# A change to a kernel

A Trainium2 kernel in raw Bass. Each change is traced through the code before it is run; then its result is given, and at the end why.

## The inputs

From the reference program:

~~~python
D_MODEL = 1024
BATCH = 1
SEQ = 2048
DEPTH = 1
HEAD_DIM = 64
N_HEADS_A = 8
N_HEADS_B = 8
WIDTH_A = N_HEADS_A * HEAD_DIM
WIDTH_B = N_HEADS_B * HEAD_DIM
MIX_WIDTH = WIDTH_A + WIDTH_B
IN_SIZES = (WIDTH_A, WIDTH_A, WIDTH_A, WIDTH_B, WIDTH_B, WIDTH_B, MIX_WIDTH)
IN_COLS = sum(IN_SIZES)
DILATED_CONFIGS = ((128, 1), (512, 4), (2048, 16))
BLK = 128
N_BUCKETS = 32
MAX_DISTANCE = 2048
LN_EPS = 1e-5
DEEPNORM_ALPHA = (2.0 * DEPTH) ** 0.25
DEEPNORM_BETA = (8.0 * DEPTH) ** -0.25
kernel_name = "hybrid_dilated_stickbreaking_deepnorm"
_drawn_inputs = setup_inputs
def setup_inputs(seed: int = 0) -> dict:
    key = jax.random.key(seed)
    ks = jax.random.split(key, 10)
    x = jax.random.normal(ks[0], (BATCH, SEQ, D_MODEL), jnp.float32)
    ln0_g = 1.0 + 0.02 * jax.random.normal(ks[1], (D_MODEL,), jnp.float32)
    ln0_b = 0.02 * jax.random.normal(ks[2], (D_MODEL,), jnp.float32)
    col_scale = np.ones((IN_COLS,), np.float32)
    offs = np.concatenate([[0], np.cumsum(IN_SIZES)])
    col_scale[offs[2]:offs[3]] = DEEPNORM_BETA
    col_scale[offs[5]:offs[6]] = DEEPNORM_BETA
    w_in = (jax.random.normal(ks[3], (DEPTH, D_MODEL, IN_COLS), jnp.float32)
            * (D_MODEL ** -0.5) * jnp.asarray(col_scale))
    w_out = (jax.random.normal(ks[4], (DEPTH, MIX_WIDTH, D_MODEL), jnp.float32)
             * (MIX_WIDTH ** -0.5) * DEEPNORM_BETA)
    b_out = 0.02 * jax.random.normal(ks[5], (DEPTH, D_MODEL), jnp.float32)
    ln_g = 1.0 + 0.02 * jax.random.normal(ks[6], (DEPTH, D_MODEL), jnp.float32)
    ln_b = 0.02 * jax.random.normal(ks[7], (DEPTH, D_MODEL), jnp.float32)
    rel_bias = 0.5 * jax.random.normal(ks[8], (N_BUCKETS, N_HEADS_A), jnp.float32)
    return {"x": x, "ln0_g": ln0_g, "ln0_b": ln0_b, "w_in": w_in, "w_out": w_out,
            "b_out": b_out, "ln_g": ln_g, "ln_b": ln_b, "rel_bias": rel_bias}
def setup_inputs(seed=0):
    import zlib
    import numpy as np
    out = dict(_drawn_inputs(seed))
    spreads = {}
    factors = {'ln0_b': 2.73, 'b_out': 3.228, 'ln_g': 2.74, 'ln_b': 2.868, 'rel_bias': 8.0}
    for name, (base, spread) in spreads.items():
        noise = np.random.default_rng([zlib.crc32(name.encode()), seed]).standard_normal(out[name].shape)
        drawn = base * np.exp(spread * noise) if base else spread * noise
        out[name] = __import__('jax').numpy.asarray(drawn.astype(out[name].dtype))
    for name, factor in factors.items():
        out[name] = (out[name] * factor).astype(out[name].dtype)
    return out
~~~

## The kernel

This version passes the check below. Parts that the changes do not touch are left out, as marked.

~~~python
from contextlib import ExitStack
import numpy as np
import concourse.bass as bass
from concourse import mybir
F32 = mybir.dt.float32
F32R = mybir.dt.float32r
ALU = mybir.AluOpType
ACT = mybir.ActivationFunctionType
T = 2048
D = 1024
DH = 64
HEADS = 8
WIDTH = HEADS * DH
IN_COLS = 6 * WIDTH + 2 * WIDTH
GATE_COL = 6 * WIDTH
P = 128
KD = D // P
TB = T // P
CH = 512
NCH = T // CH
QB = CH // P
# ... lines 22 to 62 left out
class Memory:
    def __init__(self, nc, stack):
        self.nc, self.stack = nc, stack
        self.semaphores = []
    def sb(self, name, shape, dtype=F32):
        return self.stack.enter_context(self.nc.sbuf_tensor(name, shape, dtype))
    def ps(self, name, shape=(P, CH)):
        return self.stack.enter_context(self.nc.psum_tensor(name, list(shape), F32))
    def ring(self, name, n, shape, dtype=F32):
        return [self.sb(f"{name}{i}", shape, dtype) for i in range(n)]
    def banks(self, name, n):
        return [self.ps(f"{name}{i}") for i in range(n)]
    def sems(self, name, n):
        return [self.sem(f"{name}{i}") for i in range(n)]
    def sem(self, name):
        self.semaphores.append(self.stack.enter_context(self.nc.semaphore(name)))
        return self.semaphores[-1]
SEGMENTS = (("qk", 3 * WIDTH, 2 * WIDTH, 8), ("vb", 5 * WIDTH, 0, 4), ("va", 2 * WIDTH, 0, 4),
            ("gate", GATE_COL + WIDTH, WIDTH, 4), ("qk", 0, 0, 8), ("gate", GATE_COL, 0, 4))
TILES = [(kind, row + P * j, j) for kind, _, row, tiles in SEGMENTS for j in range(tiles)]
# ... lines 83 to 89 stand in the diff
    X_SLOTS, W_SLOTS, ST_SLOTS, ACC_SLOTS, T_SLOTS, V_SLOTS = 8, 3, 2, 4, 2, 2
# ... lines 91 to 97 stand in the diff
    V_INDEX = {}
    for n, kind in enumerate(KIND):
        if kind in ("vb", "va"):
# ... lines 101 to 103 left out
    VB_FIRST = next(n for n, kind in enumerate(KIND) if kind == "vb")
    VB_LAST = max(n for n, kind in enumerate(KIND) if kind == "vb")
    def stored_by(n):
        return 16 * sum(STORES[KIND[i]] for i in range(n % ST_SLOTS, n + 1, ST_SLOTS))
    def of_kind(n, kinds):
        return sum(k in kinds for k in KIND[:n + 1])
    with ExitStack() as stack:
        m = Memory(nc, stack)
        x_sb = m.ring("x_sb", X_SLOTS, [P, D])
# ... lines 113 to 131 left out
        x_loaded = m.sems("x_loaded", X_SLOTS)
# ... lines 133 to 135 left out
                                                    m.sem("rstd_done"))
        xh_done, tp_done = m.sem("xh_done"), m.sem("tp_done")
        shift_step, shift_done, x_first_done = m.sem("shift_step"), m.sem("shift_done"), m.sem("x_first_done")
# ... lines 139 to 146 stand in the diff
        vt_done, tin_done, vtp_done = m.sem("vt_done"), m.sem("tin_done"), m.sem("vtp_done")
        vend_done, vend_stored = m.sem("vend_done"), m.sem("vend_stored")
        st_stored = m.sems("st_stored", ST_SLOTS)
# ... lines 150 to 153 left out
        def held_by(n):
            if n < MAIN:
                return n - len(first_acc) if n >= len(first_acc) else None
# ... lines 157 to 164 stand in the diff
            return w_raw[:]
        def store(sp, n):
            t, ch = GROUPS[n]
            kind, row, j = TILES[t]
            cols = slice(ch * CH, (ch + 1) * CH)
            sp.wait_ge(second_done, n + 1)
            done = st_stored[n % ST_SLOTS]
            hi, lo = st[n % ST_SLOTS][:, 0:CH], st[n % ST_SLOTS][:, CH:2 * CH]
            if kind == "qk":
                sp.dma_start(qk_hi_d[row:row + P, cols], hi).then_inc(done, 16)
                sp.dma_start(qk_lo_d[row:row + P, cols], lo).then_inc(done, 16)
            elif kind == "gate":
                sp.dma_start(gate_d[row:row + P, cols], lo).then_inc(done, 16)
            elif kind == "vb":
                sp.dma_start(dv_d[cols, 2 * j:2 * j + 2, :].rearrange("(b p) h x -> p b (h x)", p=P),
                             st[n % ST_SLOTS][:].rearrange("p (b y) -> p b y", b=QB)).then_inc(done, 16)
            else:
                src = hi.rearrange("p (b x) -> p b x", b=QB)
                for dst in (va_d[0][j, :, ch * QB:(ch + 1) * QB, :],
                            va_d[1][j, :, ch, :].rearrange("(b p) x -> p b x", p=P),
                            va_d[2][j, cols, :].rearrange("(b p) x -> p b x", p=P)):
                    sp.dma_start(dst, src).then_inc(done, 16)
        def close(sp):
            for n in range(len(GROUPS) - LEFT, len(GROUPS)):
                store(sp, n)
        def settle(sp):
            for slot in range(ST_SLOTS):
# ... lines 192 to 199 stand in the diff
                if n >= X_SLOTS:
                    sp.wait_ge(tp_done, KD * ((n - X_SLOTS) // QB + 1))
                sp.dma_start(x_sb[n % X_SLOTS][:], x[n * P:(n + 1) * P, :]) \
                    .then_inc(x_loaded[n % X_SLOTS], 16)
            def load_w(t):
                if t >= LEAD:
# ... lines 206 to 221 stand in the diff
                    sp.dma_start(h_d[i, part], h[2 + i][:].bitcast(F32)).then_inc(h_stored, 16)
            for n in range(4):
# ... lines 224 to 228 left out
            sp.wait_ge(w_split, 2)
            load_x(6)
            sp.wait_ge(w_split, 3)
# ... lines 232 to 241 left out
            for n in range(MAIN, len(GROUPS) - LEFT + 1):
                t, ch = GROUPS[n]
                if n == MAIN:
# ... lines 245 to 247 left out
                    for c in range(3):
                        sp.dma_start(x_sb[c][0:N_BUCKETS + 1, 0:TOE], onehot[:, c * TOE:(c + 1) * TOE]) \
                            .then_inc(toe_loaded, 16)
                if ch == 1 and t + 1 < W_TILES:
                    load_w(t + 1)
                if n > MAIN:
# ... lines 254 to 264 stand in the diff
        @block.gpsimd
        def _(pool):
# ... lines 267 to 269 left out
            pool.memset(ident[:], 0.0).then_inc(ident_step, 1)
# ... lines 271 to 274 left out
            for n in range(TB):
# ... lines 276 to 278 left out
                if n < QB:
                    pool.tensor_scalar(shift[:, n:n + 1], mv[:, n, 0:1], -1.0, None, ALU.mult).then_inc(shift_step, 1)
# ... lines 281 to 289 left out
            for c in range(3):
                pool.dma_start(toe_d[c], x_sb[3 + c][0:HEADS, 0:TOE]).then_inc(toe_sent, 16)
        @block.tensor
        def _(pe):
# ... lines 294 to 312 left out
            def wait_acc(n):
# ... lines 314 to 317 left out
                else:
                    pe.wait_ge(second_done, n + 1)
            def transpose_values(n):
# ... lines 321 to 324 left out
                if v >= V_SLOTS:
                    pe.wait_ge(second_done, V_GROUPS[v - V_SLOTS] + 1)
# ... lines 327 to 362 left out
        def _(act):
# ... lines 364 to 374 left out
            def normed(s):
# ... lines 376 to 380 left out
                act.activation(h_hi[g][:, k, :], tp[s % T_SLOTS][:], ACT.Copy).then_inc(hi_done, 1)
            def first(n):
                kind = KIND[n]
                if n >= ST_SLOTS:
                    act.wait_ge(st_stored[n % ST_SLOTS], stored_by(n - ST_SLOTS))
                if kind in ("vb", "va"):
# ... lines 387 to 394 left out
                    act.activation(dst[:, :, 0:DH], src, ACT.Copy).then_inc(first_done, 1)
# ... lines 396 to 398 left out
                if kind == "qk":
                    act.activation(hi.bitcast(F32R), acc_of(n)[:], ACT.Copy).then_inc(first_done, 1)
# ... lines 401 to 431 left out
            for n in range(MAIN, len(GROUPS)):
# ... lines 433 to 441 left out
                if n == MAIN + 3:
                    act.wait_ge(toe_mm, 3)
# ... lines 444 to 453 stand in the diff
                dve.wait_ge(x_loaded[n % X_SLOTS], 16 * (n // X_SLOTS + 1))
                for half in range(2):
                    last = dve.bn_stats(stats[n % 2][:, 6 * half:6 * half + 6],
                                        x_sb[n % X_SLOTS][:, half * CH:(half + 1) * CH])
                last.then_inc(stats_done, 1)
                dve.wait_ge(stats_done, n + 1)
                dve.bn_aggr(mv[:, n, :], stats[n % 2][:]).then_inc(mv_done, 1)
            def normalise(n):
                dve.wait_ge(rstd_done, n + 1)
                dve.tensor_scalar(x_sb[n % X_SLOTS][:], x_sb[n % X_SLOTS][:], mv[:, n, 0:1],
                                  rstd[:, n:n + 1], ALU.subtract, ALU.mult).then_inc(xh_done, 1)
            def low_w(t):
                dve.wait_ge(w_hi_done, t + 1)
                dve.tensor_tensor(w_lo[w_slot(t)][:], raw_of(t), w_hi[w_slot(t)][:].bitcast(F32),
                                  ALU.subtract).then_inc(w_split, 1)
            def low_h(s):
                g, k = divmod(s, KD)
                dve.wait_ge(hi_done, s + 1)
                dve.tensor_tensor(h_lo[g][:, k, :], tp[s % T_SLOTS][:], h_hi[g][:, k, :].bitcast(F32),
                                  ALU.subtract).then_inc(lo_done, 1)
            def second(n):
                kind = KIND[n]
                dve.wait_ge(first_done, n + 1)
                if kind in ("vb", "va"):
                    v = V_INDEX[n]
                    if kind == "va":
                        dve.tensor_copy(st[n % ST_SLOTS][:, CH // 2:CH], vtp[v % V_SLOTS][:, CH // 2:CH]) \
                            .then_inc(second_done, 1)
# ... lines 482 to 484 left out
                    dve.tensor_tensor(dst[:, :, DH:2 * DH].bitcast(F32R), src, dst[:, :, 0:DH],
                                      ALU.subtract).then_inc(second_done, 1)
# ... lines 487 to 492 left out
                last.then_inc(second_done, 1)
            def out_of_acc(n):
# ... lines 495 to 509 left out
                else:
                    dve.tensor_tensor(tin[v % 2][:], vt[v % 2][:, 0:CH], a[:], ALU.subtract).then_inc(tin_done, 1)
# ... lines 512 to 530 left out
            for n in range(MAIN, len(GROUPS)):
                t, ch = GROUPS[n]
                if ch == 2 and t + 1 < W_TILES:
                    low_w(t + 1)
                if n in V_INDEX:
                    out_of_acc(n)
                if n - 1 in V_INDEX:
# ... lines 538 to 557 stand in the diff
        self.banks, self.results = banks, results
        self.values = values
class HeadTiles:
    QK_LOADS = 5
    FIRST_LOADS = 2 * QK_LOADS
    def __init__(self, nc, stack, h_hi, h_lo, h_last):
        m = Memory(nc, stack)
        hi, lo = h_hi[:].rearrange("p k c -> p (k c)"), h_lo[:].rearrange("p k c -> p (k c)")
        last = h_last[:].rearrange("p k c -> p (k c)")
        self.q_hi_res, self.q_lo_res = {2: last[:, 0:T]}, {2: last[:, T:2 * T]}
        self.first_ordered = m.sem("a_first_ordered")
        self.k_both, self.q_hi2, self.q_lo0 = [hi[:, 0:T]], [hi[:, T:2 * T]], [lo[:, 0:T]]
        self.bias = [lo[:, T + 6 * P * i:T + 6 * P * (i + 1)].bitcast(F32).rearrange("p (c u) -> p c u", c=3)
                     for i in range(2)]
        self.qk_loaded, self.bias_loaded = m.sems("a_qk_loaded", 2), m.sems("bias_loaded", 2)
        self.first_loaded, self.zeros_set = m.sem("a_first_loaded"), m.sem("a_q_zeros_set")
# ... lines 574 to 592 left out
    def load_qk(self, sp, qk_hi_d, qk_lo_d, head, par, loaded, cols=slice(0, T)):
        q, k = head * DH, head * DH + WIDTH
        for tile, half, src, row in ((self.k_both, 0, qk_hi_d, k), (self.k_both, DH, qk_lo_d, k),
                                     (self.q_hi2, 0, qk_hi_d, q), (self.q_hi2, DH, qk_hi_d, q),
                                     (self.q_lo0, 0, qk_lo_d, q)):
            sp.dma_start(tile[par][half:half + DH, cols].bitcast(F32), src[bass.ds(row, DH), cols]) \
                .then_inc(loaded, 16)
    def load_bias(self, sp, toe_d, head, par):
        for c in range(3):
# ... lines 602 to 608 stand in the diff
    STEPS = len(UNITS) * QB
    GROUPS = HEADS * NCH
    LAST = [QB * n + QB - 1 for n, (h, g, c) in enumerate(UNITS) if c == 0]
    TRANSPOSE_LAG, HIGH_LAG, LOW_LAG, VALUES_LAG = 8, 8, 8, 11
    W_SLOTS, W_IN, Z_SLOTS, T_SLOTS, PART_SLOTS, Q_SLOTS = 12, 4, 2, 2, 4, 3
    Q_ROW, K_ROW = 2 * WIDTH, 3 * WIDTH
    A_GROUPS = A_TILES * NCH
# ... lines 616 to 640 left out
    DEALT = deal()
    A_END = [next(s for s in range(STEPS) if DEALT[s] >= (a + 1) * KD * 3) for a in range(A_GROUPS)]
    FIRST_FREE = next(n for n in range(GROUPS) if LAST[n] > A_END[A_TILES * (NCH - 1) - 1])
    def a_group(a):
        kind, row, _ = TILES[W_TILES + a % A_TILES]
        return kind, row, a // A_TILES
    A_STORES = [2 if a_group(a)[0] == "qk" else 1 for a in range(A_GROUPS)]
    def a_stored_by(a):
        return 16 * sum(A_STORES[a % 2:a + 1:2])
    with ExitStack() as stack:
        m = Memory(nc, stack)
        w = m.ring("w", W_IN, [P, CH])
# ... lines 653 to 663 stand in the diff
            wa_lo.append(m.sb(f"wa_lo{slot}", [P, KD, P], F32R))
        k_both.append(m.sb("kb_both0", [P, T], F32R))
        for slot in range(Q_SLOTS):
            q_hi2.append(m.sb(f"qb_hi2{slot}", [P, CH], F32R))
            q_lo0.append(m.sb(f"qb_lo0{slot}", [P, CH], F32R))
        k_both.append(m.sb("kb_both1", [P, T], F32R))
# ... lines 670 to 676 stand in the diff
        acc = m.banks("proj_a", 2)
        k_loaded = [m.sems(f"kb{par}_loaded", NCH) for par in range(2)]
        dv_loaded = [m.sems(f"dv{par}_loaded", NCH) for par in range(2)]
# ... lines 680 to 686 stand in the diff
        av_done, low_copied, sum_done, y_done = (m.sem("b_av_done"), m.sem("o_low_copied"),
                                                 m.sem("y_sum_done"), m.sem("b_y_done"))
        def store_y(sp, n):
            h, g = divmod(n, NCH)
            sp.wait_ge(y_done, n + 1)
            sp.dma_start(y_d[WIDTH + h * DH:WIDTH + (h + 1) * DH, g * CH:(g + 1) * CH], y_sum[n % 2][:]) \
                .then_inc(y_stored[n % 2], 16)
        def store_a(sp, a):
# ... lines 695 to 698 left out
            if kind == "qk":
                sp.dma_start(qk_hi_d[row:row + P, cols], hi).then_inc(a_stored[a % 2], 16)
                sp.dma_start(qk_lo_d[row:row + P, cols], lo).then_inc(a_stored[a % 2], 16)
            else:
                sp.dma_start(gate_d[row:row + P, cols], lo).then_inc(a_stored[a % 2], 16)
        def close(sp):
# ... lines 705 to 707 left out
        def _(sp):
# ... lines 709 to 717 left out
            def load_q(n):
                if n >= Q_SLOTS:
                    sp.wait_ge(z_done, LAST[n - Q_SLOTS] + 1)
                h, g = divmod(n, NCH)
                row, cols = Q_ROW + h * DH, slice(g * CH, (g + 1) * CH)
                for dst, src in ((q_hi2[n % Q_SLOTS][0:DH, :], qk_hi_d), (q_hi2[n % Q_SLOTS][DH:P, :], qk_hi_d),
                                 (q_lo0[n % Q_SLOTS][0:DH, :], qk_lo_d)):
                    sp.dma_start(dst.bitcast(F32), src[row:row + DH, cols]).then_inc(q_loaded[n % Q_SLOTS], 16)
            def load_dv(h, c):
                if h >= 2:
                    sp.wait_ge(av_done, QB_STEPS * (h - 1))
                sp.dma_start(dv[h % 2][:, c * QB:(c + 1) * QB, :].bitcast(F32),
                             dv_d[c * CH:(c + 1) * CH, h, :].rearrange("(b p) x -> p b x", p=P)) \
                    .then_inc(dv_loaded[h % 2][c], 16)
            def load_gate(n):
                if n >= 2:
                    sp.wait_ge(y_done, n - 1)
                h, g = divmod(n, NCH)
# ... lines 736 to 745 stand in the diff
                ks = slice(piece * KD // H_PIECES, (piece + 1) * KD // H_PIECES)
                tile = (h_hi, h_lo)[part][ch % 2]
                sp.dma_start(tile[:, ks, :].bitcast(F32), h_d[ch - 2, part, :, ks, :]).then_inc(h_loaded[ch % 2], 16)
            def load_first(upto):
                cols = slice(0, T - CH) if upto < NCH else slice(T - CH, T)
                stored = A_TILES * (upto - 1) + 4
                sp.wait_ge(a_done, A_TILES * (NCH - 1))
                sp.wait_ge(a_stored[stored % 2], a_stored_by(stored))
# ... lines 754 to 778 left out
            for a in range(A_GROUPS):
                if 2 < a + 2 < A_GROUPS:
                    plan(A_END[a] + 1, load_wa, a + 2)
                if a + 1 < A_GROUPS:
                    plan(A_END[a] + 3, store_a, sp, a)
            for ch in (2, 3):
                for piece in range(2 * H_PIECES):
                    plan(A_END[A_TILES * (ch - 1) - 1] + 2 + 2 * piece, load_h, ch, piece)
# ... lines 787 to 800 stand in the diff
            load_wa(2)
            load_k(0, 2)
            front.settle(sp)
            sp.dma_start(ends[:], vend_d.rearrange("(h d) b -> d h b", d=DH)).then_inc(ends_loaded, 16)
# ... lines 805 to 807 left out
            for s in range(STEPS + VALUES_LAG + 8):
                for what, args in later.get(s, ()):
# ... lines 810 to 820 stand in the diff
                if n == GROUPS - 1:
                    pool.wait_ge(a_done, A_GROUPS)
                    pool.wait_ge(heads.zeros_set, 1)
                    pool.wait_ge(heads.first_loaded, 16 * HeadTiles.FIRST_LOADS)
                    heads.order(pool, 2, 0, heads.first_ordered)
# ... lines 826 to 834 left out
                pool.tensor_tensor(y_sum[n % 2][:], y_sum[n % 2][:], gate[n % 2][:], ALU.mult).then_inc(y_done, 1)
                if n == 1:
                    for semaphore in front.spent:
                        pool.sem_clear(semaphore)
        @block.tensor
        def _(pe):
            def scores(n):
                (h, g, c), i = UNITS[n // QB], n % QB
                group = h * NCH + g
                if c == g and i == 0:
                    pe.wait_ge(k_loaded[h % 2][g], 32 * (h // 2 + 1))
                    pe.wait_ge(q_loaded[group % Q_SLOTS], 48 * (group // Q_SLOTS + 1))
# ... lines 847 to 864 left out
            def values(n):
# ... lines 866 to 876 left out
                pe.matmul(o[:, cols], dv[h % 2][:, c * QB + j, :], WT_lo[n % PART_SLOTS][:, cols],
                          start=False, stop=n in LAST).then_inc(av_done, 1)
            def project(steps):
                for step in steps:
                    a, rest = divmod(step, KD * 3)
# ... lines 882 to 888 stand in the diff
                            pe.wait_ge(a_second, a - 1)
                    wt, ht = ((wa_hi, h_hi), (wa_hi, h_lo), (wa_lo, h_hi))[part]
                    last = pe.matmul(acc[a % 2][:], wt[a % 2][:, k, :], ht[ch % 2][:, k, :],
                                     start=rest == 0, stop=rest == KD * 3 - 1)
                    if rest == KD * 3 - 1:
                        last.then_inc(a_done, 1)
            project(range(FIRST))
            pe.wait_ge(q_zeros_set, Q_SLOTS)
            pe.wait_ge(front.second_done, front.groups)
# ... lines 898 to 907 left out
        def _(act):
# ... lines 909 to 922 left out
            def copy_low(group):
                act.wait_ge(av_done, LAST[group] + 1)
                if group >= 2:
                    act.wait_ge(sum_done, group - 1)
                act.activation(o_low[group % 2][:], o_ps[group % 2][DH:P, :], ACT.Copy).then_inc(low_copied, 1)
            def first(a):
                act.wait_ge(a_done, a + 1)
                if a >= 2:
                    act.wait_ge(a_stored[a % 2], a_stored_by(a - 2))
                hi = st[a % 2][:, 0:CH]
                if a_group(a)[0] == "qk":
                    act.activation(hi.bitcast(F32R), acc[a % 2][:], ACT.Copy).then_inc(a_first, 1)
                else:
                    act.activation(hi, acc[a % 2][:], ACT.Sigmoid).then_inc(a_first, 1)
            act.wait_ge(front.h_stored, front.h_count)
# ... lines 938 to 948 left out
        def _(dve):
# ... lines 950 to 964 left out
            def low_part(n):
# ... lines 966 to 969 left out
                dve.tensor_tensor(WT_lo[n % PART_SLOTS][:, cols], t_ps[n % T_SLOTS][:, cols],
                                  WT_hi[n % PART_SLOTS][:, cols].bitcast(F32), ALU.subtract).then_inc(lo_done, 1)
            def add_halves(group):
                dve.wait_ge(low_copied, group + 1)
                if group >= 2:
                    dve.wait_ge(y_stored[group % 2], 16 * (group // 2))
                dve.tensor_tensor(y_sum[group % 2][:], o_ps[group % 2][0:DH, :], o_low[group % 2][:],
                                  ALU.add).then_inc(sum_done, 1)
            def second(a):
                dve.wait_ge(a_first, a + 1)
                hi, lo = st[a % 2][:, 0:CH], st[a % 2][:, CH:2 * CH]
                if a_group(a)[0] == "qk":
                    dve.tensor_tensor(lo.bitcast(F32R), acc[a % 2][:], hi, ALU.subtract).then_inc(a_second, 1)
# ... lines 983 to 985 left out
            dve.wait_ge(zeros_set, 1)
            dve.wait_ge(mask_loaded, 16)
# ... lines 988 to 993 stand in the diff
                    if A_END[a] == s - 1:
                        second(a)
                if s - VALUES_LAG - 1 in LAST:
                    add_halves(LAST.index(s - VALUES_LAG - 1))
    stored = [(a_stored[slot], a_stored_by(A_GROUPS - 2 + slot)) for slot in range(2)]
    stored += [(y_stored[slot], 16 * GROUPS // 2) for slot in range(2)]
    return StickEnd(close, stored, [(w_done, STEPS), (lo_done, STEPS), (a_second, A_GROUPS)], (sum_done, GROUPS),
                    (av_done, QB_STEPS * (HEADS - 1)))
def dilated_phase(nc, block, stick, heads, tail, w_out, qk_hi_d, qk_lo_d, gate_d, va_d, toe_d, ident, y_d):
    TURN_HEADS = 2
    PAIRS = HEADS // TURN_HEADS
    NTILE = TB
    ORDER = (2, 1, 0)
# ... lines 1007 to 1023 left out
    STEPS = TURN_HEADS * NB
    PER_BANK = CH // DH
# ... lines 1026 to 1031 left out
    NEG_SLOTS, SCORE_SLOTS, PART_SLOTS = 2, 4, 8
    BANKS_AFTER = [[bank for bank in range(OBANKS)
                    if bank in [bank_of(t[0], t[1]) for t in bunch if t[1] % PER_BANK == PER_BANK - 1]] for bunch, _ in BUNCHES]
    with ExitStack() as stack:
# ... lines 1036 to 1051 left out
        v_loaded = m.sems("va_loaded", 3)
# ... lines 1053 to 1063 left out
        y_done, gated = m.sem("y_transposed"), m.sem("gated")
        y_stored = m.sem("a_y_stored")
# ... lines 1066 to 1153 left out
        def _(pe):
# ... lines 1155 to 1200 left out
            def values(it, b):
                par, bunch = b // NB, BUNCHES[b % NB][0]
                if b == 0 and isinstance(it, int) and it == 0:
                    pe.wait_ge(*stick.results)
                pe.wait_ge(copy_done, 2 + at(it, STEPS, b + 1))
                for c, idx, r, n, nk, col in bunch:
# ... lines 1207 to 1211 left out
                    place = idx % PER_BANK
# ... lines 1213 to 1218 left out
            def transpose_pair(pair):
                pe.wait_ge(merged, 1 + at(pair, 2, 2))
                for ch in range(NCH):
# ... lines 1222 to 1225 left out
                    last.then_inc(y_done, 1)
# ... lines 1227 to 1237 left out
        def _(act):
# ... lines 1239 to 1248 left out
            def take_out(it, par, bank, b):
                n = par * OBANKS + bank
                act.wait_ge(pv_done, PART_SLOTS + at(it, STEPS, b + 1))
                c, part = ORDER[bank // (NTILE // PER_BANK)], bank % (NTILE // PER_BANK)
                act.activation(rows[par][:, c, PER_BANK * part:PER_BANK * (part + 1), 0:DH],
                               o_ps[n % 2][:].rearrange("p (i d) -> p i d", d=DH), ACT.Copy).then_inc(rows_done, 1)
# ... lines 1255 to 1267 left out
                    exp_weights(before, 1)
            run_turns(act, one_step)
        @block.vector
        def _(dve):
            dve.sem_inc(gated, 2)
            def minima(it, b):
                par, bunch = b // NB, BUNCHES[b % NB][0]
                if b % NB == 0:
                    dve.wait_ge(bias_loaded[par], at(it, 48, 48))
                    if not (isinstance(it, int) and it == 0):
# ... lines 1278 to 1316 left out
            def apply_gate(pair, ch):
                if ch == 0:
                    dve.wait_ge(gate_loaded, at(pair, 16, 16))
                dve.wait_ge(y_done, NCH + at(pair, NCH, ch + 1))
# ... lines 1321 to 1337 left out
        def _(pool):
            def merge(it, par):
                h = at(it, 2, par)
                pool.wait_ge(weigh_done, h + 1)
                if par == 0:
                    pool.wait_ge(y_done, at(it, NCH, NCH))
# ... lines 1344 to 1385 left out
class Tail:
# ... lines 1387 to 1389 left out
    def __init__(self, nc, stack, heads, h_hi, h_lo):
        m = Memory(nc, stack)
        self.rows = m.ring("rows", 2, [P, 3, TB, ROW])
        self.moved = m.sb("moved", [P, 2, TB, ROW])
        self.y_pos = m.sb("y_pos", [P, TB, P])
        self.term = m.sb("term", [P, TB, DH])
        self.gate = m.sb("gate_a", [P, T])
        self.neg_m = m.sb("neg_m", [P, TB])
        self.diff, self.weight, self.den, self.factor = (m.sb(name, [P, 3, TB])
                                                         for name in ("diff", "weight", "den", "factor"))
        hi, lo = h_hi[:].rearrange("p k c -> p (k c)"), h_lo[:].rearrange("p k c -> p (k c)")
        self.wo_hi = [hi[:, i * D:(i + 1) * D] for i in range(self.AHEAD)]
        self.wo_lo = [hi[:, (self.AHEAD + i) * D:(self.AHEAD + i + 1) * D] for i in range(self.AHEAD)]
        tokens = self.FIRST * P
        self.y_raw, self.y_hi, self.y_lo = (
            tile[:, 0:self.K_AHEAD * tokens].rearrange("p (k t) -> p k t", t=tokens)
            for tile in (heads.q_hi_res[2], lo, heads.q_lo_res[2]))
        mid = (KD - 1 - self.K_AHEAD) * tokens
        self.mid_hi, self.mid_lo = (
            lo[:, self.K_AHEAD * tokens + i * mid:self.K_AHEAD * tokens + (i + 1) * mid]
            .rearrange("p (k t) -> p k t", t=tokens) for i in range(2))
        self.wo_raw = [self.rows[0][:].rearrange("p c n x -> p (c n x)")[:, i * D:(i + 1) * D] for i in range(self.RAW)]
        self.rows_back, self.gate_loaded = m.sem("rows_back"), m.sem("gate_a_loaded")
        self.raw_loaded, self.y_loaded = m.sems("wo_raw_loaded", self.RAW), m.sem("y_ahead_loaded")
        self.ahead_hi, self.ahead_done = m.sem("ahead_hi"), m.sem("ahead_done")
# ... lines 1415 to 1435 left out
def output_phase(nc, block, banks, tail, x, mv_all, rstd_all, y_d, w_out, ident, ln0_g, ln0_b, b_out, ln_g, ln_b, out):
# ... lines 1437 to 1443 left out
    Y_SLOTS = 2
    SPLIT_BEHIND = {n: n + FIRST + 1 for n in range(1, 5)}
    SPLIT_BEHIND.update({n: n + FIRST for n in range(6, TB - FIRST)})
    with ExitStack() as stack:
# ... lines 1448 to 1459 left out
        mv = m.ring("mv4_", 2, [P, 2])
        rstd = m.ring("rstd4_", 2, [P, 1])
# ... lines 1462 to 1502 left out
        def _(sp):
            def load_y(n):
                if n >= FIRST + Y_SLOTS:
                    sp.wait_ge(y_split, n - FIRST - Y_SLOTS + 1)
                slot, cols = n % Y_SLOTS, slice(n * P, (n + 1) * P)
# ... lines 1508 to 1617 left out
        def _(act):
# ... lines 1619 to 1625 left out
            def high_y(n):
                slot = n % Y_SLOTS
# ... lines 1628 to 1650 left out
        def _(dve):
# ... lines 1652 to 1691 left out
            def split_y(n):
                slot = n % Y_SLOTS
# ... lines 1694 to 1701 left out
            def add_base(n):
# ... lines 1703 to 1721 left out
                dve.bn_aggr(mv[n % 2][:], stats[n % 2][:]).then_inc(mv_done, 1)
            def normalise(n):
# ... lines 1724 to 1730 left out
                for i, cols in enumerate(pieces):
                    dve.scalar_tensor_tensor(r[:, cols], u[n % 2][:, cols], mv[n % 2][:, 0:1], g_row[:, cols],
                                             ALU.subtract, ALU.mult).then_inc(norm_step, 1)
# ... lines 1734 to 1741 left out
            dve.tensor_tensor(mid_lo, mid_raw[:], mid_hi.bitcast(F32), ALU.subtract).then_inc(mid_split, 1)
# ... lines 1743 to 1771 left out
def build(nc, x, ln0_g, ln0_b, w_tiles, w_out, b_out, ln_g, ln_b, rel_bias, onehot, mask, out):
    toe_d = nc.dram_tensor("toe_d", [3, HEADS, TOE], F32)
    qk_hi_d = nc.dram_tensor("qk_hi_d", [4 * WIDTH, T], F32)
    qk_lo_d = nc.dram_tensor("qk_lo_d", [4 * WIDTH, T], F32)
    gate_d = nc.dram_tensor("gate_d", [2 * WIDTH, T], F32)
    va_d = [nc.dram_tensor("va1_d", [HEADS // 2, P, TB, 2 * DH], F32),
            nc.dram_tensor("va4_d", [HEADS // 2, CH, NCH, 2 * DH], F32),
            nc.dram_tensor("va16_d", [HEADS // 2, T, 2 * DH], F32)]
# ... lines 1780 to 1786 stand in the diff
        mv = stack.enter_context(nc.sbuf_tensor("mv", [P, TB, 2], F32))
        rstd = stack.enter_context(nc.sbuf_tensor("rstd", [P, TB], F32))
        stack.enter_context(nc.sbuf_tensor("gap_before_h", [P, 16], F32))
        toe_sent = Memory(nc, stack).sem("toe_sent")
        with ExitStack() as held:
            h_hi = [held.enter_context(nc.sbuf_tensor("h_hi0", [P, KD, CH], F32R))]
            h_lo = [held.enter_context(nc.sbuf_tensor("h_lo0", [P, KD, CH], F32R))]
            with nc.Block() as block:
                h_hi.append(held.enter_context(nc.sbuf_tensor("h_hi1", [P, KD, CH], F32R)))
                with ExitStack() as mixing:
                    h_lo.append(mixing.enter_context(nc.sbuf_tensor("h_lo1", [P, KD, CH], F32R)))
                    with ExitStack() as front:
# ... lines 1799 to 1810 stand in the diff
                                      y_d)
                output_phase(nc, block, banks, tail, x, mv, rstd, y_d, w_out, ident, ln0_g, ln0_b, b_out, ln_g, ln_b, out)
# ... lines 1813 to 1817 left out
def kernel(x, ln0_g, ln0_b, w_in, w_out, b_out, ln_g, ln_b, rel_bias):
    from concourse import bacc
    from concourse.bass_utils import run_bass_kernel_spmd
    x2, w_tiles = lay_out(x, w_in)
# ... lines 1822 to 1837 left out
~~~

## The check

Each version is built for the chip and then run in the instruction-level simulator with its race detector on. The run must end, and the outputs must be finite and agree with the reference within bounds. A version can fail by a data race, a semaphore race, a deadlock, NaN or inf, wrong values, a read of memory that it has not written, or a refusal by the build. The simulator fills memory that was never written with NaN and refuses most reads of bytes that still belong to an earlier tile. The race detector takes semaphore waits and drains, with what follows from them, as order. Queue order serves between TensorE's matmuls and transposes, except in the row-tile case below; on another engine it does not order a compute instruction's write after an earlier compute instruction's read, whatever the distance. It also counts as data races, when nothing orders them, two engines on one PSUM bank and 32-partition quadrant, reads included; two matmuls from different row tiles of one tiling mode into one bank and quadrant; and two Pool instructions in which different Q7 cores both read or both write the same 16 partitions, the cores being counted from each operand's start partition. A wait on an engine's compute instruction covers its earlier compute instructions. Most reads of SBUF or PSUM bytes last written under another tensor's name are refused, padding included.

## Change 1, to the kernel above

~~~diff
--- before.py
+++ after.py
@@ -83,7 +83,7 @@
 W_TILES = 20
 A_TILES = len(TILES) - W_TILES
 def front_phase(nc, block, x, w_tiles, ln_g, ln_b, rel_bias, onehot, toe_d, qk_hi_d, qk_lo_d, gate_d, va_d, dv_d,
-                vend_d, wa_d, h_d, toe_sent, ident, mv, rstd, h_hi, h_lo):
+                vend_d, h_d, toe_sent, ident, mv, rstd, h_hi, h_lo):
     LEAD = 3
     STEPS = NCH * KD
     TAKEN_AT = (1, 3, 5)
@@ -91,7 +91,6 @@
     GROUPS = [(t, ch) for ch in range(NCH) for t in range(LEAD)]
     GROUPS += [(t, ch) for t in range(LEAD, W_TILES) for ch in range(NCH)]
     MAIN = LEAD * NCH
-    A_AT, A_SLOTS = (36, 38, 40, 42, 44, 46, 66, 68, 70, 72, 74, 76), 4
     H_FIRST = 26
     LEFT = 2
     KIND = [TILES[t][0] for t, _ in GROUPS]
@@ -139,8 +138,7 @@
         full_done, hi_done, lo_done = m.sem("h_full_done"), m.sem("h_hi_done"), m.sem("h_lo_done")
         toe_mm, toe_out = m.sem("toe_mm"), m.sem("toe_out")
         w_first_loaded = m.sems("w_first_loaded", LEAD)
-        wa_loaded, wa_stored = m.sems("wa_raw_loaded", A_SLOTS), m.sems("wa_stored", A_SLOTS)
-        wa_hi_done, wa_split, h_stored = m.sem("wa_hi_done"), m.sem("wa_split"), m.sem("h_stored")
+        h_stored = m.sem("h_stored")
         w_loaded, w_hi_done, w_split = m.sem("w_loaded"), m.sem("w_hi_done"), m.sem("w_split")
         proj_done = m.sem("proj_done")
         first_done, second_done = m.sem("first_done"), m.sem("second_done")
@@ -157,8 +155,6 @@
             if n < MAIN + ACC_SLOTS:
                 return max(i for i in range(MAIN) if i % len(first_acc) == n % ACC_SLOTS)
             return n - ACC_SLOTS
-        def wa_slot(a, part):
-            return x_sb[2 * (a % A_SLOTS) + part][:].rearrange("p (k c) -> p k c", k=KD)
         def raw_of(t):
             if 0 < t < LEAD:
                 return x_sb[X_SLOTS - LEAD + t][:].rearrange("p (k c) -> p k c", k=KD)
@@ -192,8 +188,6 @@
                 sp.wait_ge(st_stored[slot], stored_by(len(GROUPS) - ST_SLOTS + slot))
             sp.wait_ge(vend_stored, 16)
             sp.wait_ge(h_stored, 16 * 4)
-            for slot in range(A_SLOTS):
-                sp.wait_ge(wa_stored[slot], 32 * A_TILES // A_SLOTS)
         @block.sync
         def _(sp):
             def load_x(n):
@@ -206,16 +200,6 @@
                     sp.wait_ge(w_split, t)
                 done = w_first_loaded[t] if t < LEAD else w_loaded
                 sp.dma_start(raw_of(t), w_tiles[t]).then_inc(done, 16)
-            def load_wa(a):
-                if a == 0:
-                    sp.wait_ge(toe_sent, 16 * 3)
-                if a >= A_SLOTS:
-                    sp.wait_ge(wa_stored[a % A_SLOTS], 32 * (a // A_SLOTS))
-                sp.dma_start(wa_slot(a, 0), w_tiles[W_TILES + a]).then_inc(wa_loaded[a % A_SLOTS], 16)
-            def store_wa(a):
-                sp.wait_ge(wa_split, a + 1)
-                for part in range(2):
-                    sp.dma_start(wa_d[a, part], wa_slot(a, 1 - part)).then_inc(wa_stored[a % A_SLOTS], 16)
             def store_h(i):
                 sp.wait_ge(lo_done, STEPS)
                 for part, h in enumerate((h_hi, h_lo)):
@@ -254,11 +238,6 @@
                     store(sp, n - 1)
                 if n in (H_FIRST, H_FIRST + 4):
                     store_h((n - H_FIRST) // 4)
-                for a, place in enumerate(A_AT):
-                    if n == place - 4:
-                        load_wa(a)
-                    if n == place + 1:
-                        store_wa(a)
                 if n == VB_LAST + 3:
                     sp.wait_ge(vend_done, 4 * NCH)
                     sp.dma_start(vend_d.rearrange("(j p) b -> p j b", p=P), vend[:]).then_inc(vend_stored, 16)
@@ -444,10 +423,6 @@
                     for c in range(3):
                         act.activation(x_sb[3 + c][0:HEADS, 0:TOE], toe_ps[c][0:HEADS, 0:TOE], ACT.Copy,
                                        scale=1.0 / SCALE).then_inc(toe_out, 1)
-                if n in A_AT:
-                    a = A_AT.index(n)
-                    act.wait_ge(wa_loaded[a % A_SLOTS], 16 * (a // A_SLOTS + 1))
-                    act.activation(wa_slot(a, 1).bitcast(F32R), wa_slot(a, 0), ACT.Copy).then_inc(wa_hi_done, 1)
         @block.vector
         def _(dve):
             def moments(n):
@@ -538,20 +513,17 @@
                     second(n - 1)
                 if n not in V_INDEX:
                     second(n)
-                if n in A_AT:
-                    a = A_AT.index(n)
-                    dve.wait_ge(wa_hi_done, a + 1)
-                    dve.tensor_tensor(wa_slot(a, 0).bitcast(F32R), wa_slot(a, 0), wa_slot(a, 1),
-                                      ALU.subtract).then_inc(wa_split, 1)
-        return FrontEnd(m.semaphores, close, settle, second_done, len(GROUPS), h_stored, wa_stored,
-                        32 * A_TILES // A_SLOTS, w_split, W_TILES)
+        toe_free = (toe_sent, 16 * 3)
+        return FrontEnd(m.semaphores, close, settle, second_done, len(GROUPS), h_stored, toe_free, w_split, W_TILES,
+                        [(st_stored[slot], stored_by(len(GROUPS) - ST_SLOTS + slot)) for slot in range(ST_SLOTS)])
 class FrontEnd:
-    def __init__(self, spent, close, settle, second_done, groups, h_stored, wa_stored, wa_counts, w_split, w_tiles):
+    def __init__(self, spent, close, settle, second_done, groups, h_stored, toe_free, w_split, w_tiles, stores):
         self.spent, self.close, self.settle = spent, close, settle
         self.second_done, self.groups = second_done, groups
         self.h_stored, self.h_count = h_stored, 16 * 4
-        self.wa_stored, self.wa_counts = wa_stored, wa_counts
+        self.toe_free = toe_free
         self.w_split, self.w_tiles = w_split, w_tiles
+        self.stores = stores
 class StickEnd:
     def __init__(self, close, stored, banks, results, values):
         self.close, self.stored = close, stored
@@ -602,7 +574,7 @@
             row = toe_d[c, bass.ds(head, 1), 1:TOE]
             sp.dma_start(self.bias[par][:, c, :], bass.AP(row.tensor, row.offset, [[1, P], [1, 2 * P]])) \
                 .then_inc(self.bias_loaded[par], 16)
-def stick_phase(nc, block, front, heads, a_stored, y_stored, h_hi, h_lo, wa_d, h_d, qk_hi_d, qk_lo_d, gate_d, dv_d, vend_d,
+def stick_phase(nc, block, front, heads, a_stored, y_stored, h_hi, h_lo, w_tiles, h_d, qk_hi_d, qk_lo_d, gate_d, dv_d, vend_d,
                 toe_d, mask, ident, y_d):
     QB_STEPS = NCH * (NCH + 1) // 2 * QB
     UNITS = [(h, g, c) for h in range(HEADS) for g in range(NCH) for c in range(g, -1, -1)]
@@ -653,11 +625,13 @@
         W = m.ring("W", W_SLOTS, [P, CH])
         gate = m.ring("gate", 2, [DH, CH])
         ends = m.sb("ends", [DH, HEADS, TB])
-        m.sb("gap_ends", [P, 1408])
+        o_low = m.ring("o_low", 2, [DH, CH])
+        m.sb("gap_ends", [P, 384])
         m.sb("gap_values", [P, 512])
         dv = m.ring("dv", 2, [P, TB, 2 * DH], F32R)
         zeros = m.sb("zeros", [P, CH])
         m.sb("gap_weights", [P, 512])
+        wa_raw = m.sb("wa_raw", [P, KD, P])
         wa_hi, wa_lo, q_hi2, q_lo0, k_both = [], [], [], [], []
         for slot in range(2):
             wa_hi.append(m.sb(f"wa_hi{slot}", [P, KD, P], F32R))
@@ -670,7 +644,6 @@
         st = m.ring("st_a", 2, [P, 2 * CH])
         WT_hi = m.ring("WT_hi", PART_SLOTS, [P, CH], F32R)
         WT_lo = m.ring("WT_lo", PART_SLOTS, [P, CH], F32R)
-        o_low = m.ring("o_low", 2, [DH, CH])
         y_sum = m.ring("y_sum", 2, [DH, CH])
         ones_above = m.sb("ones_above", [P, CH])
         z_ps, t_ps, o_ps = m.banks("z_ps", Z_SLOTS), m.banks("wt_ps", T_SLOTS), m.banks("o_ps", 2)
@@ -680,7 +653,8 @@
         q_loaded, gate_loaded = m.sems("qb_loaded", Q_SLOTS), m.sems("b_gate_loaded", 2)
         ends_loaded, mask_loaded, ends_added = m.sem("ends_loaded"), m.sem("mask_loaded"), m.sem("ends_added")
         zeros_set, q_zeros_set = m.sem("b_zeros_set"), m.sem("b_q_zeros_set")
-        wa_loaded, h_loaded = m.sems("wa_loaded", 2), m.sems("h_loaded", 2)
+        wa_loaded, h_loaded = m.sem("wa_loaded"), m.sems("h_loaded", 2)
+        wa_hi_done, wa_split = m.sem("wa_hi_done"), m.sem("wa_split")
         a_done, a_first, a_second = m.sem("a_done"), m.sem("a_first"), m.sem("a_second")
         z_done, w_done, scan_done = m.sem("z_done"), m.sem("w_done"), m.sem("scan_done")
         t_done, hi_done, lo_done = m.sem("wt_done"), m.sem("wt_hi_done"), m.sem("wt_lo_done")
@@ -736,10 +710,9 @@
                 sp.dma_start(gate[n % 2][:], gate_d[WIDTH + h * DH:WIDTH + (h + 1) * DH, g * CH:(g + 1) * CH]) \
                     .then_inc(gate_loaded[n % 2], 16)
             def load_wa(a):
-                if a >= 2:
-                    sp.wait_ge(a_done, a - 1)
-                for part, tile in enumerate((wa_hi, wa_lo)):
-                    sp.dma_start(tile[a % 2][:].bitcast(F32), wa_d[a % A_TILES, part]).then_inc(wa_loaded[a % 2], 16)
+                if a >= 1:
+                    sp.wait_ge(wa_split, a)
+                sp.dma_start(wa_raw[:], w_tiles[W_TILES + a % A_TILES]).then_inc(wa_loaded, 16)
             def load_h(ch, piece):
                 sp.wait_ge(a_done, A_TILES * (ch - 1))
                 part, piece = divmod(piece, H_PIECES)
@@ -787,14 +760,12 @@
             plan(A_END[A_TILES * (NCH - 1) - 1] + 6, load_first, NCH - 1)
             plan(A_END[A_TILES * (NCH - 1) - 1] + 8, load_first_bias)
             plan(A_END[A_TILES * (NCH - 1) + 4] + 8, load_first, NCH)
-            for slot in range(3):
-                sp.wait_ge(front.wa_stored[slot], front.wa_counts)
+            sp.wait_ge(*front.toe_free)
             load_wa(0)
+            load_wa(1)
             load_k(0, 0)
-            sp.wait_ge(front.wa_stored[3], front.wa_counts)
             load_q(0)
             sp.dma_start(ones_above[:], mask).then_inc(mask_loaded, 16)
-            load_wa(1)
             load_k(0, 1)
             load_q(1)
             front.close(sp)
@@ -810,11 +781,30 @@
                     what(*args)
         @block.gpsimd
         def _(pool):
-            pool.wait_ge(front.wa_stored[3], front.wa_counts)
+            def split_wa(a):
+                pool.wait_ge(wa_loaded, 16 * (a + 1))
+                if a >= 2:
+                    pool.wait_ge(a_done, a - 1)
+                pool.tensor_copy(wa_hi[a % 2][:], wa_raw[:]).then_inc(wa_hi_done, 1)
+                pool.wait_ge(wa_hi_done, a + 1)
+                pool.tensor_tensor(wa_lo[a % 2][:], wa_raw[:], wa_hi[a % 2][:].bitcast(F32),
+                                   ALU.subtract).then_inc(wa_split, 1)
+            pool.wait_ge(*front.toe_free)
+            split_wa(0)
+            split_wa(1)
+            pool.wait_ge(wa_split, 2)
             pool.wait_ge(front.w_split, front.w_tiles)
             for slot in range(Q_SLOTS):
                 pool.memset(q_lo0[slot][DH:P, :].bitcast(F32), 0.0).then_inc(q_zeros_set, 1)
+            pool.wait_ge(q_zeros_set, Q_SLOTS)
+            split = 2
             for n in range(GROUPS):
+                if n >= 1:
+                    pool.wait_ge(y_done, n)
+                while split < A_GROUPS and A_END[split - 2] + 1 <= LAST[n] + VALUES_LAG + 3:
+                    split_wa(split)
+                    split += 1
+                pool.wait_ge(wa_split, split)
                 if n == FIRST_FREE:
                     pool.wait_ge(a_done, A_TILES * (NCH - 1))
                     heads.set_zeros(pool, heads.q_lo0[0])
@@ -882,7 +872,7 @@
                     k, part = divmod(rest, 3)
                     ch = a // A_TILES
                     if rest == 0:
-                        pe.wait_ge(wa_loaded[a % 2], 32 * (a // 2 + 1))
+                        pe.wait_ge(wa_split, a + 1)
                         if ch >= 2 and a % A_TILES == 0:
                             pe.wait_ge(h_loaded[ch % 2], 16 * 2 * H_PIECES)
                         if a >= 2:
@@ -988,6 +978,9 @@
             for s in range(STEPS + VALUES_LAG + 2):
                 if s < STEPS:
                     scan(s)
+                if s == LOW_LAG:
+                    for landed, count in front.stores:
+                        dve.wait_ge(landed, count)
                 if 0 <= s - LOW_LAG < STEPS:
                     low_part(s - LOW_LAG)
                 for a in range(A_GROUPS):
@@ -1780,7 +1773,6 @@
     dv_d = nc.dram_tensor("dv_d", [T, HEADS, 2 * DH], F32)
     vend_d = nc.dram_tensor("vend_d", [WIDTH, TB], F32)
     y_d = nc.dram_tensor("y_d", [2 * WIDTH, T], F32)
-    wa_d = nc.dram_tensor("wa_d", [A_TILES, 2, P, KD, P], F32)
     h_d = nc.dram_tensor("h_d", [2, 2, P, KD, CH], F32)
     with ExitStack() as stack:
         ident = stack.enter_context(nc.sbuf_tensor("ident", [P, P], F32))
@@ -1799,12 +1791,12 @@
                         front_hi = h_hi + [front.enter_context(nc.sbuf_tensor(f"h_hi{ch}", [P, KD, CH], F32R)) for ch in (2, 3)]
                         front_lo = h_lo + [front.enter_context(nc.sbuf_tensor(f"h_lo{ch}", [P, KD, CH], F32R)) for ch in (2, 3)]
                         front_end = front_phase(nc, block, x, w_tiles, ln0_g, ln0_b, rel_bias, onehot, toe_d, qk_hi_d, qk_lo_d,
-                                                gate_d, va_d, dv_d, vend_d, wa_d, h_d, toe_sent, ident, mv, rstd, front_hi,
+                                                gate_d, va_d, dv_d, vend_d, h_d, toe_sent, ident, mv, rstd, front_hi,
                                                 front_lo)
                     heads = HeadTiles(nc, held, h_hi[0], h_lo[0], h_hi[1])
                     between = Memory(nc, held)
                     a_stored, b_stored = between.sems("a_stored", 2), between.sems("b_y_stored", 2)
-                    stick_end = stick_phase(nc, block, front_end, heads, a_stored, b_stored, h_hi, h_lo, wa_d, h_d, qk_hi_d,
+                    stick_end = stick_phase(nc, block, front_end, heads, a_stored, b_stored, h_hi, h_lo, w_tiles, h_d, qk_hi_d,
                                             qk_lo_d, gate_d, dv_d, vend_d, toe_d, mask, ident, y_d)
                 tail = Tail(nc, held, heads, h_hi[0], h_lo[0])
                 banks = dilated_phase(nc, block, stick_end, heads, tail, w_out, qk_hi_d, qk_lo_d, gate_d, va_d, toe_d, ident,
~~~

### Trace

1. Hunks in order.
- Signature, `A_AT`, `A_SLOTS`: `wa_d` and the front's schedule for splitting the A weights go.
- Semaphores `wa_loaded`, `wa_stored`, `wa_hi_done`, `wa_split` leave the front; `wa_slot` goes, so `x_sb` loses that late use.
- - `load_wa`, `store_wa`, the ACT copy, the DVE subtraction and `settle`'s loop over `wa_stored` go.
- `FrontEnd` carries `toe_free` and `stores`.
- Stick allocation: `o_low` moves before `gap_ends` (1408 to 384), `wa_raw` is new after `gap_weights`.
- Stick semaphores: one `wa_loaded`, plus `wa_hi_done`, `wa_split`.
- SP: `load_wa` reads `w_tiles`; initial order changes.
- Pool: `split_wa`, waits around it, a `while` in the group loop.
- PE waits `wa_split`; DVE waits `front.stores` at `s == LOW_LAG`.
- `wa_d` and arguments in `build` go.

2. Space and addresses. Per partition, `o_low` is 2 x 2048 = 4096 bytes; `gap_ends` shrinks by 1024 x 4 = 4096, so `dv` and `zeros` stay put. `wa_raw` is 8 x 128 x 4 = 4096, and `o_low` leaves from after `WT_lo`, so `y_sum` and `ones_above` stay put. Everything from `wa_hi0` to `WT_lo` moves up 4096 and the end is unchanged. Relative to the phase base: `w` 0-8192, `W` to 32768, `gate` to 36864, `ends` to 37376, `o_low` to 41472, `gap_ends` to 43008, `gap_values` to 45056, `dv` to 61440, `zeros` to 63488, `gap_weights` to 65536. Then `wa_raw` to 69632, the four `wa` tiles to 86016, `kb_both0` to 94208, three q slots to 106496, `kb_both1` to 114688, `st_a` to 122880, `WT_hi` to 131072, `WT_lo` to 139264.

3. What lies beneath? In `build`, the front stack holds `h_hi2`, `h_hi3`, `h_lo2`, `h_lo3` first: 4 x 16384 = 65536. Then come `x_sb`, 65536-98304, if `HeadTiles` (partly left out) allocates no SBUF. So `wa_raw` is `x_sb[0]`, the four tiles are `x_sb[1..4]`, `kb_both0` is slots 5 and 6, q slot 0 is slot 7; later front tiles follow, in lines left out.

4. Is the early write of those slots ordered? SP reaches `load_wa(0)` after the front's loop to n = 78, whose `store(sp, 77)` waits `second_done` 78; then `sp.wait_ge(*front.toe_free)`. The toe DMAs read slots 3-5 and `toe_sent` 48 covers them. Slots 0-2 were read by PE before `toe_mm` 3, then ACT, then Pool's DMA. Slots 6 and 7 held raw tiles 1 and 2, split long before, and then x blocks, whose last readers, PE's transposes, come before `second_done` 78. Pool's writes to `wa_hi` and `wa_lo` follow `wa_loaded`, hence SP's position. These slots are covered.

5. q slots 1 and 2 now sit at 98304-106496, beyond `x_sb`. The likely tenants are `w_raw` and a weight slot 0, though the lines are left out. `w_raw` is finished by `w_split` 20. With three slots, tile 18 uses slot 0 and tile 19 slot 1; groups 72-75 belong to tile 18 and are complete at `second_done` 78. The memsets also wait `front.w_split`. Nothing visible conflicts.

6. `o_low` now lies over `h_lo2`. ACT waits `front.h_stored` at its start, and `copy_low` waits `av_done`, after PE's wait on `front.second_done, front.groups`. Matmul readers and h stores are both past.

7. Can `WT_lo` overwrite the front's `st` while a store reads it? `low_part(0)` runs at s = 8, before the values lag of 11, so a dependence on loads after `settle` does not protect it. The added loop waits `st_stored` for both slots at s = 8, ahead of `low_part(0)`. Slots 2 and 3 of `WT_lo` take the bytes of the former `o_low`, and this wait orders those stores. `WT_hi` newly takes only bytes that `WT_lo` had before; compute on them is finished through PE's `second_done` wait, and a store that may still read them is ordered by the wait at s = 8, which reaches ACT through `lo_done` and `t_done`.

8. Do these waits race with `sem_clear`? Pool clears `front.spent` at n == 1, after the group's sums. `add_halves(1)` runs on DVE at s = 11 + 12 = 23, after the waits at s = 8. `toe_sent` belongs to another `Memory`, not to `spent`. The clear is ordered.

9. `wa_raw` reuse. `load_wa(a)` waits `wa_split` a, given by the subtraction, the last reader of the earlier contents. `split_wa(a)` waits `wa_loaded` 16(a + 1), and only one such DMA is ever in flight, so partial counts cannot mix; the Trainium skill warns of exactly that for two DMAs sharing a semaphore. `wa_hi_done` orders copy before subtraction. For a >= 2, `a_done` a - 1 frees slot a % 2: split 2 waits for group 0, split 47 for group 45.

10. Pool operands and cores. All are SBUF, starting at partition 0; outputs are F32R tiles with an F32 view as input. The `q_lo0` memsets start at partition 64, so another set of cores serves those partitions; `wa_split` 2 and `q_zeros_set` 3 stand on either side. In the loop `y_done` n precedes splits and `wa_split` follows them. `set_zeros` is followed by that group's product, whose `y_done` covers it.

11. Deadlock at start: SP's `load_wa(1)` needs `wa_split` 1, which needs load 0 and `toe_sent` only. `load_wa(2)` needs `wa_split` 2, also independent of PE. `front.close` depends on front engines, not on the stick. Closed by `if a >= 2`.

12. In the loop: `LAST` begins 3, 11, 23, 39, 43. At n = 0 splits with A_END[a-2] + 1 <= 17 run; at n = 3 the bound is 53. A group a that PE enters by step LAST[n] + 11 has A_END[a-2] below that, so its split is included by iteration n. The a_done it needs ends by step LAST[n] + 13, when PE is computing group n + 1, needing group n - 1's bank rather than group n's product. At n = 31 all 48 are split before `a_done` 48 is awaited.

13. Could SP be blocked before `load_wa(a)` on `y_done` n + 1? Load a is planned at A_END[a-2] + 1 <= LAST[n] + 14. The steps of `store_y` and `load_gate` are in lines left out; an earlier or equal step would close a cycle. The bound with its 3 looks matched to them, but that is not shown. In the other direction `load_wa(a + 1)` needs split a, whose iteration depends only on work planned before.

14. Removed waits: `wa_stored` on SP and Pool guarded `x_sb`; `toe_free` replaces it. DVE gets the same order through `mask_loaded`, a DMA issued after it. Values: the same tiles split into high and residual, `a % A_TILES` as before.

15. Forecast: no fault is met on the printed lines. The riskiest new access is `WT_lo` over the front's store tiles, closed by `dve.wait_ge(landed, count)`. The remaining doubt is the unseen SP plan, which could deadlock, then an unseen tile under the shifted range, which could race. A pass is expected.

Verdict before the run: it passes the check (chance of passing: 75 in 100).

### Result

The version failed with a data race.

~~~text
RaceCondition: Single-core race (core 0)
WRITE(neg_s0) without proper synchronization with prior op READ(o_low1) which is DVE instruction #965, but this WRITE is only synchronized with DVE instructions through #964.
Prior Instruction I-14259 : DVE TensorTensor wait:S[b_y_stored1]>=240 out=[dt.float32@y_sum1_set:[[512, 64], [1, 512]]] in=[dt.float32@o_ps1_set:[[512, 64], [1, 512]], dt.float32@o_low1_set:[[512, 64], [1, 512]]] op=AluOpType.add  update:S[y_sum_done]++1
Current Instruction I-16698 : DVE TENSOR_TENSOR_REDUCE_ADD_MIN out=[dt.float32@neg_s0_set:[[512, 128], [1, 128]], dt.float32@rows0_set+2176:[[3168, 128], [1, 1]]] in=[dt.float32@s_ps0_set:[[512, 128], [1, 128]], dt.float32@h_lo0_set+2687:[[4096, 128], [-1, 128]], 300000000000000000000000000000000000000, -0.125] isa_opcode=174 verify=True op_name=TENSOR_TENSOR_REDUCE_ADD_MIN rd1_en=True subdim=0 shape=CustomDveShape.TTSS imm2=0.0 row=1 perf_max=0 stateful=False 
~~~

## Trying a fix

The message sets the first dilated `minima`, I-16698, writing `neg_s0`, against I-14259, DVE #965, which reads `o_low1`. The prior line's wait for `b_y_stored1` 240 is 16 * (31 // 2), so it is `add_halves(31)`, the last group. The writer is ordered only through #964, and DVE queue order does not put a write after an earlier read. The change set this off by moving `o_low` to bytes 37376-41472, formerly free inside `gap_ends`; the later phase's `neg_s0` lies over part of them. A repair can put `sum_done` 32 before DVE's first dilated write. `stick.results` is that pair, but the printed wait on it is PE's, before `values`. A wait before `dve.sem_inc(gated, 2)` covers every dilated DVE write, so other tiles over either `o_low` slot too, and whatever awaits that increment. Moving `o_low` back would cost the room that `wa_raw` uses.

~~~diff
--- before.py
+++ after.py
@@ -1263,4 +1263,5 @@
         @block.vector
         def _(dve):
+            dve.wait_ge(*stick.results)
             dve.sem_inc(gated, 2)
             def minima(it, b):
~~~

`sum_done` 32 is raised by `add_halves(31)` itself, issued by DVE before this wait, so the read of `o_low1` is ordered and no cycle arises: nothing that group needs waits on a dilated instruction. No space or count changes. The remaining risk is a second race hidden by this one: tiles from `wa_hi0` to `WT_lo` moved up 4096 bytes, and the dilated tiles over them, with their waits, are mostly in left-out lines. Chance of passing: 72 in 100.

The patched version passed the check.

The run confirms that a wait for `sum_done` 32 ahead of DVE's dilated writes removes the race; nothing was run on a chip. The patch cures it with the completion of the read itself. It also orders the `gated` increment after `add_halves(31)`, which the message does not ask for. That the increment must come after the wait is unproven; the wait could stand behind it, before the first `minima`.

## Why change 1 failed

The deciding rule is the check's: on DVE, queue order does not order a write after an earlier read, whatever the distance; a wait or a drain must. Before the change `o_low` lay behind `WT_lo`, away from this writer, and the pad under the writer had no user in the stick phase.

Chip: likely only the checker objects. The Trainium skill's VectorE page draws the next operation as held until the last input is consumed and the pipe drains, though it adds that an unheld one starts earlier.

The trace in hindsight. Steps 2 and 6 stopped short, though what they state holds; the false step is 15, which expected a pass. Step 2 noted that `gap_ends` shrank but did not ask what the pad was for. Step 6 looked only at the front tiles beneath `o_low`; no step compared its bytes with the phase that comes after.

The printed `Tail` would have raised the question. With `ROW` 66 (3168 words per `rows` tile, as the message confirms), its tiles sum to 55104 bytes. Releasing `h_lo1` puts the base 16384 bytes lower, so the tail would end at 38720 on step 2's scale, if no unseen tile intervenes. From there the next phase's tiles run on inside the old pad 37376-43008, where `o_low` now lies.

Step 15 therefore named the wrong riskiest access. The SP deadlock that it feared did not occur: the patched version leaves that plan as it was and ran to the end.

To carry over. When a tile moves into a former pad, compare its bytes with the tiles of the next phase as well as the previous one, and find a wait or a drain, or what follows from them, that orders its last read before the first later write, even when both run on DVE.
